# A change to a kernel

A Trainium2 kernel in raw Bass. Each change is traced through the code before it is run; then its result is given, and at the end why.

## The inputs

From the reference program:

~~~python
D_MODEL = 1024
BATCH = 1
SEQ = 256
DEPTH = 1
DEC_BATCH = 1
DEC_SEQ = 2048
PAST_LEN = 256
GRID_W = 64
N_HEADS_A = 8
HEAD_DIM = 64
W_A = N_HEADS_A * HEAD_DIM
W_B = 512
CONV_K = 31
CONV_PAD = CONV_K // 2
WIN_R_MAX = 8
WIN_C = 16
EPS = 1e-6
PROJ_SPLITS = (W_A, 2 * W_A, 3 * W_A, 4 * W_A, 4 * W_A + 2 * W_B, 4 * W_A + 3 * W_B)
D_IN = 4 * W_A + 3 * W_B + 2 * D_MODEL
kernel_name = "gated_natten_conformer_prefix_diffusion"
_drawn_inputs = setup_inputs
def setup_inputs(seed: int = 0) -> dict:
    key = jax.random.key(seed)
    ks = jax.random.split(key, 20)
    n = jax.random.normal
    f32 = jnp.float32
    return {
        "x_prompt": n(ks[0], (BATCH, SEQ, D_MODEL), f32),
        "x_sample": n(ks[1], (DEC_BATCH, DEC_SEQ, D_MODEL), f32),
        "cache_k": n(ks[2], (DEC_BATCH, DEPTH, PAST_LEN, N_HEADS_A, HEAD_DIM), f32),
        "cache_v": n(ks[3], (DEC_BATCH, DEPTH, PAST_LEN, N_HEADS_A, HEAD_DIM), f32),
        "c": n(ks[4], (DEC_BATCH, D_MODEL), f32),
        "c_ctx": n(ks[5], (D_MODEL,), f32),
        "rms_g": 1.0 + 0.1 * n(ks[6], (DEPTH, D_MODEL), f32),
        "w_ada": 0.5 * D_MODEL ** -0.5 * n(ks[7], (DEPTH, D_MODEL, 3 * D_MODEL), f32),
        "b_ada": 0.01 * n(ks[8], (DEPTH, 3 * D_MODEL), f32),
        "w_in": D_MODEL ** -0.5 * n(ks[9], (DEPTH, D_MODEL, D_IN), f32),
        "b_in": 0.01 * n(ks[10], (DEPTH, D_IN), f32),
        "rel_bias": 0.1 * n(ks[11], (DEPTH, N_HEADS_A, 2 * WIN_R_MAX - 1, 2 * WIN_C - 1), f32),
        "dw_w": CONV_K ** -0.5 * n(ks[12], (DEPTH, CONV_K, W_B), f32),
        "dw_b": 0.01 * n(ks[13], (DEPTH, W_B), f32),
        "ln_g": 1.0 + 0.1 * n(ks[14], (DEPTH, W_B), f32),
        "ln_b": 0.01 * n(ks[15], (DEPTH, W_B), f32),
        "w_proj_a": W_A ** -0.5 * n(ks[16], (DEPTH, W_A, D_MODEL), f32),
        "w_proj_b": W_B ** -0.5 * n(ks[17], (DEPTH, W_B, D_MODEL), f32),
        "w_out": D_MODEL ** -0.5 * n(ks[18], (DEPTH, D_MODEL, D_MODEL), f32),
        "final_g": 1.0 + 0.1 * n(ks[19], (D_MODEL,), f32),
    }
def setup_inputs(seed=0):
    import zlib
    import numpy as np
    out = dict(_drawn_inputs(seed))
    spreads = {}
    factors = {'cache_k': 8.0,
     'cache_v': 7.398,
     'b_ada': 4.474,
     'b_in': 6.309,
     'rel_bias': 64.0,
     'dw_b': 8.0,
     'ln_g': 7.644,
     'ln_b': 64.0}
    for name, (base, spread) in spreads.items():
        noise = np.random.default_rng([zlib.crc32(name.encode()), seed]).standard_normal(out[name].shape)
        drawn = base * np.exp(spread * noise) if base else spread * noise
        out[name] = __import__('jax').numpy.asarray(drawn.astype(out[name].dtype))
    for name, factor in factors.items():
        out[name] = (out[name] * factor).astype(out[name].dtype)
    return out
~~~

## The kernel

This version passes the check below. Parts that the changes do not touch are left out, as marked.

~~~python
from contextlib import ExitStack
import numpy as np
import concourse.bass as bass
from concourse import mybir
F32 = mybir.dt.float32
F32R = mybir.dt.float32r
BF16 = mybir.dt.bfloat16
ALU = mybir.AluOpType
ACT = mybir.ActivationFunctionType
AX_X = mybir.AxisListType.X
ds = bass.ds
P = 128
D = 1024
KC = D // P
LAT, CTX = 2048, 256
TOK = LAT + CTX
HEADS, DH = 8, 64
WA = WB = 512
# ... lines 19 to 21 left out
EPS = 1e-6
# ... lines 23 to 28 left out
R_BIN, R_DWB, R_LNG, R_LNB, R_RMS, R_BADA, R_C = 0, 44, 48, 52, 56, 64, 88
# ... lines 30 to 56 left out
        kind = blocks[n][0]
# ... lines 58 to 72 left out
def modulation(nc, io, cst, hT_hi, hT_lo):
# ... lines 74 to 77 left out
    for u, (kind, n, c) in enumerate(units):
        if kind not in ("sk", "ck"):
# ... lines 80 to 85 left out
    for u, (kind, n, c) in enumerate(units):
        if kind not in ("v", "glu"):
            n_act += 1
            on_act[u] = n_act
        if kind in dve_kinds:
# ... lines 91 to 95 left out
    for u, (kind, n, c) in enumerate(units):
        if kind in ("gate", "glu"):
# ... lines 98 to 106 left out
        if kind in split_kinds:
# ... lines 108 to 110 left out
        if kind in ("q", "k", "ck", "v"):
# ... lines 112 to 119 left out
    for u, (kind, n, c) in enumerate(units):
# ... lines 121 to 126 left out
    taps_at, at = {}, 0
# ... lines 128 to 150 left out
    io.gate = nc.dram_tensor("gate_rows_dram", (2, D), F32, kind="Internal").ap()
    io.q_hi, io.q_lo = (nc.dram_tensor(f"q_{h}_rows", (WA, TOK), F32, kind="Internal").ap() for h in ("hi", "lo"))
    io.k_hi, io.k_lo = (nc.dram_tensor(f"k_{h}_rows", (WA, KW), F32, kind="Internal").ap() for h in ("hi", "lo"))
    io.mem = mem = nc.sbuf_base - 2 * KC * HT_W * 4 - 4 * D
    used = [0]
    def put(name, shape, dtype=F32, at=None):
# ... lines 157 to 160 left out
        return nc.alloc_sbuf_tensor_at(name, shape, dtype, offset=mem + at), at
    io.stack = ctx = ExitStack()
    sem = lambda n: ctx.enter_context(nc.semaphore(n))
    h_hi, h_lo, hi_at, lo_at = {}, {}, {}, {}
    for c, (_, w) in enumerate(CHUNKS):
        h_hi[c], hi_at[c] = put(f"h_hi{c}", [P, KC, w], F32R)
        h_lo[c], lo_at[c] = put(f"h_lo{c}", [P, KC, w], F32R)
    w_hi, _ = put("w_hi", [P, 3, KC, P], F32R)
    w_lo, _ = put("w_lo", [P, 3, KC, P], F32R)
    raw, _ = put("w_raw", [P, 2, KC, P])
    ostg, out_at = put("out_stage", [P, 3, 512])
    ohi, _ = put("out_hi", [P, 3, 512], F32R, at=out_at)
    hf, hf_at = put("h_f32", [P, 3, 512])
    olo, _ = put("out_lo", [P, 3, 512], F32R, at=hf_at)
    silu_c, _ = put("silu_c", [P, 2 * KC])
    ssum, _ = put("ssum", [P, 18])
    tmp, _ = put("rms_tmp", [P, 4])
    rstd, _ = put("rstd", [P, 18])
    half, _ = put("minus_half", [P, 4])
    scale1, _ = put("scale1", [P, KC, 2], at=out_at + 1024)
    bias1, _ = put("scale_bias1", [P, KC], at=out_at + 1024 + 64)
    ones, _ = put("ones_col", [P, 1])
    u_buf, u_at = put("glu_out", [P, UW])
    acc, acc_at = put("conv_acc", [P, 2, 776])
    vbias, _ = put("v_bias", [P, WA])
    square = nc.alloc_sbuf_tensor_at("square", [P, D], BF16, offset=mem + u_at + 16384)
    rows, _ = put("param_rows", [P, P], at=out_at)
    c_rows, _ = put("cond_rows", [2 * KC, P], at=out_at + 512)
    taps, _ = put("tap_rows", [P, P], at=out_at + 1536)
# ... lines 190 to 192 left out
    ada_row, _ = put("ada_row", [2, 2, 512], at=out_at + 2048)
    table_pad, _ = put("table_pad", [HEADS, BT], at=hi_at[4])
    wgate, _ = put("w_gate", [P, KC, 256], at=u_at)
    ck, _ = put("cache_keys", [P, 2, WA], at=u_at)
    gacc, _ = put("gate_acc", [P, 2, 256], at=acc_at)
    grow, _ = put("gate_row", [1, 2, 256], at=acc_at + 2048)
    gbias, _ = put("gate_bias", [1, 2, 256], at=acc_at + 4096)
    io.banks = banks = ctx.enter_context(nc.psum_tensor("banks", [P, 8, 512], F32))
# ... lines 201 to 204 left out
    ident_in, rows_in, c_in, x_in = sem("ident_in"), sem("rows_in"), sem("c_in"), [sem(f"x_in{c}") for c in range(5)]
    ada_in, gate_in, gb_in, vb_in = [sem(f"ada_in{i}") for i in range(4)], sem("gate_in"), [sem("gate_bias_in0"), sem("gate_bias_in1")], sem("vb_in")
    tab_zero, tab_in, tab_out = sem("tab_zero"), sem("tab_in"), sem("tab_out")
    turned, cols_out, silu_done, ada_mm, mod_done = sem("turned"), sem("cols_out"), sem("silu_done"), sem("ada_turned"), sem("mod_done")
    ada_sum, ada_out = sem("ada_sum"), sem("ada_out")
    half_set, ones_set, sq_done, rms_done, xn_done = sem("half_set"), sem("ones_set"), sem("sq_done"), sem("rms_done"), sem("xn_done")
    tr_done, hf_done, hi_done, lo_done = sem("tr_done"), sem("hf_done"), sem("h_hi_done"), sem("h_lo_done")
    w_in, w_hid, w_lod = [sem("w_in0"), sem("w_in1")], sem("w_hi_done"), sem("w_lo_done")
    mm, ev_act, ev_dve = sem("unit_mm"), sem("evac_act"), sem("evac_dve")
    out_d, conv_d = [sem(f"out_dma{s}") for s in range(3)], [sem("conv_dma0"), sem("conv_dma1")]
    u_pad, tap_done = sem("u_pad"), sem("tap_done")
    gacc_done, gmm_done, grow_done, grow_out = sem("gate_acc_done"), sem("gate_mm"), sem("gate_row_done"), sem("gate_row_out")
    gchain = sem("gate_chain")
    low_d, ck_in, full_done = [sem(f"low_dma{s}") for s in range(3)], sem("ck_in"), sem("k_full")
# ... lines 219 to 234 left out
        col = blocks[n][1]
# ... lines 236 to 282 left out
        for u, (kind, n, c) in enumerate(units):
# ... lines 284 to 349 left out
    def front_pool(pool):
        pool.memset(half[:], -0.5).then_inc(half_set, 1)
        pool.wait_ge(half_set, 1)
        tiles = 0
        for j, c in enumerate(PREP):
# ... lines 355 to 357 left out
            pool.wait_ge(sq_done, tiles)
            if j:
                pool.wait_ge(rms_done, 2 * j)
            pool.tensor_scalar(tmp[:, 0:w], ssum[:, t], 1.0 / D, EPS, ALU.mult, ALU.add).then_inc(rms_done, 1)
            pool.wait_ge(rms_done, 2 * j + 1)
            pool.tensor_tensor(rstd[:, t], tmp[:, 0:w], half[:, 0:w], ALU.pow).then_inc(rms_done, 1)
    def front_act(act):
# ... lines 365 to 371 left out
        def squares(c):
            act.wait_ge(x_in[c], 16)
            for t in range(CHUNKS[c][1] // P):
                if sq[0]:
                    act.wait_ge(sq_done, sq[0])
                act.activation(square[:], xs[c][:, t], ACT.Square,
                               accum_out=ssum[:, 4 * c + t:4 * c + t + 1]).then_inc(sq_done, 1)
                sq[0] += 1
        def high(n):
            act.wait_ge(w_in[n % 2], 16 * (n // 2 + 1))
            if n >= 3:
                act.wait_ge(mm, last_unit[n - 3] + 1)
            scale = -DH ** -0.5 if blocks[n][0] == "q" else 1.0
            act.activation(w_hi[:, n % 3], raw[:, n % 2], ACT.Copy, scale=scale).then_inc(w_hid, 1)
        def modulate(s):
# ... lines 387 to 393 left out
            act.activation(hf[:, s % 3, 0:w], psX[:, s % 3, 0:w], ACT.Identity,
                           bias=cst.shift[:, k, g:g + 1], scale=cst.scale[:, k, g:g + 1]).then_inc(hf_done, 1)
        def evict(u):
# ... lines 397 to 402 left out
            act.wait_ge(mm, u + 1)
# ... lines 404 to 416 left out
            if kind == "ck":
                act.activation(ohi[:, s, 0:w], src, ACT.Copy).then_inc(ev_act, 1)
            elif kind == "sk":
                act.activation(ostg[:, s, 0:w], src, ACT.Copy).then_inc(ev_act, 1)
# ... lines 421 to 457 left out
    def front_dve(dve):
# ... lines 459 to 471 left out
        dve.tensor_scalar(cst.qbias[:], cst.cols[:, 0:4], -DH ** -0.5, None, ALU.mult).then_inc(cols_out, 1)
        dve.tensor_scalar(bias1[:], cst.cols[:, R_BADA + KC:R_BADA + 2 * KC], 1.0, None, ALU.add).then_inc(cols_out, 1)
# ... lines 474 to 479 left out
        def low(n):
            dve.wait_ge(w_hid, n + 1)
            scale = -DH ** -0.5 if blocks[n][0] == "q" else 1.0
            dve.scalar_tensor_tensor(w_lo[:, n % 3], raw[:, n % 2], scale, w_hi[:, n % 3].bitcast(F32), ALU.mult,
                                     ALU.subtract).then_inc(w_lod, 1)
        def coefficients(i):
# ... lines 486 to 492 left out
            dve.tensor_tensor(cst.shift[:, k], ps_ada[i % 2][:, 0],
                              wide(cst.cols[:, R_BADA + 2 * i:R_BADA + 2 * i + 2]), ALU.add).then_inc(mod_done, 1)
            dve.wait_ge(mod_done, 3 * i + 1)
            dve.tensor_tensor(cst.scale[:, k], scale1[:, k], wide(cst.cols[:, R_RMS + 2 * i:R_RMS + 2 * i + 2]),
                              ALU.mult).then_inc(mod_done, 1)
# ... lines 498 to 549 left out
        def gate_bias(g):
# ... lines 551 to 554 left out
            dve.tensor_tensor(grow[:], psG[0:1].rearrange("p (e n) -> p e n", e=2),
                              gbias[:, g % 2].unsqueeze(1).to_broadcast([1, 2, 256]), ALU.add).then_inc(grow_done, 1)
        for u in range(12, len(units)):
            kind, n, c = units[u]
            col = blocks[n][1]
            if kind == "v":
# ... lines 561 to 565 left out
                dve.wait_ge(mm, u + 1)
                vcol = slice(col - V0, col - V0 + 256)
                dve.tensor_tensor(ostg[:, s, 256 * (c % 2):256 * (c % 2) + 256], ps[:, u % 4, 0:256],
                                  vbias[:, vcol], ALU.add).then_inc(ev_dve, 1)
# ... lines 570 to 587 left out
            if kind == "glu":
# ... lines 589 to 595 left out
                dve.wait_ge(mm, u + 1)
                dve.wait_ge(ev_act, on_act[gate_unit[u]])
                dve.scalar_tensor_tensor(u_buf[:, at:at + w], ps[:, u % 4, 0:w], cst.cols[:, col // P:col // P + 1],
                                         hf[:, sigs[u] % 3, 0:w], ALU.add, ALU.mult).then_inc(ev_dve, 1)
# ... lines 600 to 633 left out
    def front_pe(pe):
# ... lines 635 to 639 left out
        def ada_products(i, kcs):
# ... lines 641 to 644 left out
            for kc in kcs:
                last = pe.matmul(ps_sum[i % 2], sc[:, kc], wada[i][:, :, kc], start=(kc == 0), stop=(kc == KC - 1))
            if kcs[-1] == KC - 1:
                last.then_inc(ada_sum, 1)
        def turn_row(i):
            pe.wait_ge(ada_out, i + 1)
            for h in range(2):
                for m in range(2):
                    at = 256 * h + P * m
                    last = pe.transpose(ps_ada[i % 2][:, h, m], ada_row[:, i % 2, at:at + P], cst.ident[0:2, 0:2])
            last.then_inc(ada_mm, 1)
# ... lines 656 to 670 left out
        def products(u, k):
            kind, n, c = units[u]
            s = n % 3
            first, last = k == 0, k == KC - 1
            if kind == "v":
                e, at = (4, P * c - LAT) if P * c >= LAT else (c // 4, P * (c % 4))
                tok = slice(at, at + P)
# ... lines 678 to 687 left out
            if last:
                op.then_inc(mm, 1)
        def turn_keys(u):
# ... lines 691 to 699 left out
            tr.then_inc(mm, 1)
# ... lines 701 to 731 left out
        for u in range(12, len(units)):
# ... lines 733 to 738 left out
            if u in gates_due:
                g = gates_due[u]
                pe.wait_ge(gacc_done, 2 * g + 2)
                if g == 0:
                    pe.wait_ge(sq_done, 18)
# ... lines 744 to 748 left out
    io.front = (front_sync, front_pool, front_act, front_dve, front_pe)
    io.za_stored = za_stored
    io.front_stored, io.qkv_stored, io.unit_mm, io.units_of_part = (
        front_stored, qkv_stored, mm, [spot(nb - 1, c) + 1 for c in range(4)])
    io.ev_act, io.ev_dve, io.all_units, io.all_act, io.all_dve = ev_act, ev_dve, len(units), n_act, n_dve
# ... lines 754 to 756 left out
BANDS = [(0, 12, 0), (4, 16, 1), (12, 16, 1), (20, 12, 2)]
SETS = [(0, 24, 0), (8, 32, 1), (24, 32, 1), (40, 24, 2)]
# ... lines 759 to 761 left out
BT = 24 * BW_C
# ... lines 763 to 765 left out
TPH = LT + CTX // P
NG = 3
NT = HEADS * TPH
# ... lines 769 to 789 left out
def attend(nc, io, cst):
    ctx = io.stack
    sem = lambda n: ctx.enter_context(nc.semaphore(n))
    used = [0]
    def put(name, shape, dtype=F32):
        at = used[0]
        used[0] = (at + int(np.prod(shape[1:])) * 4 + 31) // 32 * 32
        return nc.alloc_sbuf_tensor_at(name, shape, dtype, offset=io.mem + at)
# ... lines 798 to 807 left out
    io.scores_at = used[0]
# ... lines 809 to 813 left out
    io.attn_end, io.room = 181280, nc.sbuf_top - io.mem
    assert used[0] <= io.attn_end
    banks = io.banks
# ... lines 817 to 819 left out
    qk_in, v_in, win_in = [sem("qk_in0"), sem("qk_in1")], [sem("v_in0"), sem("v_in1")], sem("win_in")
    mask_in, z_in, zero_set = sem("mask_in"), [sem("z_in0"), sem("z_in1")], sem("zero_set")
    col_done, tab_done = sem("cols_done"), sem("tables_done")
    s_mm, red, exp_done = sem("scores_mm"), sem("minima"), sem("exp_done")
    tr_done, pt_dve, pt_act, pv_done, z_scaled = (sem("probs_turned"), sem("pt_dve"), sem("pt_act"), sem("pv_done"),
                                                  sem("z_scaled"))
    inv_done, wide_done, y_done, y_out = sem("inv_done"), sem("inv_spread"), sem("y_done"), [sem("y_out0"), sem("y_out1")]
# ... lines 827 to 830 left out
    def keys_of(buf, n, i):
        if i >= LT:
            return None, buf[n % 2][:, LAT:TOK]
        kr0, nr, _ = BANDS[i // 4]
        kc0, w, _ = SETS[i % 4]
# ... lines 836 to 841 left out
    def wait_bank(pe, bank):
        if bank >= 4:
            pe.wait_ge(exp_done, NT)
        elif bank == 3:
            pe.wait_ge(tail_stage.lin_done, 4)
        elif bank == 2:
            pe.wait_ge(y_done, PPH * HEADS)
        else:
            pe.wait_ge(pt_dve, NT)
            pe.wait_ge(pt_act, NT)
# ... lines 852 to 856 left out
        at = LAT // 2 * part + 512 * half
        return rows, slice(at, at + 512), slice(512 * part, 512 * part + 512)
    def store_y(sp, n, part):
        sp.wait_ge(y_done, PPH * n + Y_PARTS[part][1])
        for half in range(2):
            rows, tok, at = y_rows(n, half, part)
            sp.dma_start(io.ya[rows, tok], y_sb[DH * half:DH * half + DH, n % 2, at]).then_inc(y_out[n % 2], 16)
    def store_last_y(sp):
        store_y(sp, HEADS - 1, 2)
    def wait_y_stored(sp):
        for u in range(2):
            sp.wait_ge(y_out[u], 96 * HEADS // 2)
    io.wait_bank, io.store_last_y, io.wait_y_stored = wait_bank, store_last_y, wait_y_stored
    tail_stage = tail(nc, io, cst)
# ... lines 871 to 880 left out
    def _(sp):
# ... lines 882 to 914 left out
        def load_z(n):
            if n >= 2:
                sp.wait_ge(y_done, PPH * (n - 1))
            for half in range(2):
                for part in range(3):
                    rows, tok, at = y_rows(n, half, part)
# ... lines 921 to 944 left out
        sp.wait_ge(y_out[0], 96 * HEADS // 2)
        sp.wait_ge(y_out[1], 96 * (HEADS // 2 - 1) + 32)
        tail_stage.load_ya(sp, 0)
        store_y(sp, HEADS - 1, 1)
        for done in (s_mm, pv_done, red, exp_done):
            sp.wait_ge(done, NT)
        tail_stage.sync(sp)
    @block.tensor
    def _(pe):
# ... lines 954 to 993 left out
        def weigh_values(k):
            m = 2 * k
            n = BODY[m][0]
            if m % TPH == 0:
                pe.wait_ge(v_in[n % 2], 288 * (n // 2 + 1))
            pe.wait_ge(wide_done, k + 1)
            if k:
                pe.wait_ge(y_done, k)
            pe.transpose(ps_inv, inv_wide[:, k % 2].rearrange("p e d -> p (e d)"), cst.ident[:])
            pe.wait_ge(pt_act, m + 2)
            pe.wait_ge(pt_dve, m + 2)
            both = [values_of(m), values_of(m + 1)]
            for j in range(max(len(b) for b in both)):
                for e in range(2):
                    if j < len(both[e]):
                        rows, slot, v = both[e][j]
                        last = j == len(both[e]) - 1
                        op = pe.matmul(ps_o[DH * e:DH * e + DH], v, pT[0:rows, (m + e) % 4, slot], start=(j == 0), stop=last)
                        if last:
                            op.then_inc(pv_done, 1)
        scores(0)
        scores(1)
        for m in range(NT + 1):
            if m < NT:
# ... lines 1018 to 1027 stand in the diff
        def soften(m):
            n, i = BODY[m]
            nk = n_keys(i)
            if m % TPH == 0:
# ... lines 1032 to 1035 left out
            if nk:
                off = T_OFF[BANDS[i // 4][2], SETS[i % 4][2]]
                dve.tensor_tensor_reduce(s_sb[:, m % 2, 0:nk + CTX], ps_s[m % 2][:, 512 - nk:768],
                                         tables[n % 2][:, off:off + nk + CTX], 1.0, 3e38, ALU.add, ALU.min,
# ... lines 1040 to 1058 left out
        def gate_out(k):
            n, at = divmod(k, PPH)
            if at == 0:
                dve.wait_ge(z_in[n % 2], 96 * (n // 2 + 1))
                if n >= 2:
                    dve.wait_ge(y_out[n % 2], 96 * (n // 2))
# ... lines 1065 to 1075 left out
            dve.tensor_tensor(scaled, i_t, z, ALU.mult).then_inc(z_scaled, 1)
            dve.wait_ge(z_scaled, k + 1)
            dve.tensor_tensor(y, o, scaled, ALU.mult).then_inc(y_done, 1)
        soften(0)
        soften(1)
        for m in range(NT + 2):
            if m < NT:
# ... lines 1083 to 1087 left out
            if m + 2 < NT:
                soften(m + 2)
            tail_stage.early_dve(dve, m)
        tail_stage.dve(dve)
    @block.scalar
    def _(act):
        front_act(act)
        def exponents(m):
# ... lines 1096 to 1103 left out
            act.activation(p_sb[:, m % 2, 0:nk + CTX], src, ACT.Exp, bias=stat[:, m % 4, 0:1], scale=-1.0,
                           accum_out=sums[:, m % 4:m % 4 + 1]).then_inc(exp_done, 1)
        def copy_rest(m):
# ... lines 1107 to 1112 left out
            act.activation(pT[:, m % 4, 3 + first:6], ps_t[1][:, first:3], ACT.Copy).then_inc(pt_act, 1)
        def spread(k):
# ... lines 1115 to 1117 left out
            act.activation(inv_wide[:, k % 2], inv[:, k % 2].unsqueeze(2).to_broadcast([P, 2, DH]), ACT.Copy).then_inc(wide_done, 1)
# ... lines 1119 to 1129 left out
    def _(pool):
# ... lines 1131 to 1135 left out
        def bias_tables(n):
# ... lines 1137 to 1145 left out
            for ct, (c0, w) in enumerate(COL_TYPES):
                pool.tensor_tensor(win_c[:, ct, 0:16 * w].rearrange("p (r c) -> p r c", c=w),
                                   cmask[:, ct, 0:w].unsqueeze(1).to_broadcast([P, 16, w]), win[:, :, c0:c0 + w],
                                   ALU.subtract).then_inc(col_done, 1)
            pool.wait_ge(col_done, 3 * n + 3)
            for (rt, ct), off in T_OFF.items():
                (r0, nr), w = ROW_TYPES[rt], COL_TYPES[ct][1]
                op = pool.tensor_tensor(tables[u][:, off:off + nr * w].rearrange("p (r c) -> p r c", c=w),
                                        win_c[:, ct, w * r0:w * (r0 + nr)].rearrange("p (r c) -> p r c", c=w),
                                        rmask[:, rt, 0:nr].unsqueeze(2).to_broadcast([P, nr, w]), ALU.add)
# ... lines 1156 to 1163 left out
        for n in range(1, HEADS):
            bias_tables(n)
            if n in (3, 5):
                tail_stage.early_pool(pool, [n - 3, n - 2])
        tail_stage.pool(pool)
MC = [(0, 256), (256, 512), (768, 512), (1280, 512), (1792, 512)]
NTOK = TOK // P
TILE_CHUNK = [0, 0] + [c for c in range(1, 5) for _ in range(4)]
RING = [4, 5, 0, 1, 2, 3]
OUT_BANKS = [6, 7, 4, 5, 0, 1, 2, 3]
OUT_TILES = list(range(14, NTOK)) + list(range(14))
OUT_UNITS = [(p, h) for p in range(NTOK) for h in range(2)]
M_UNITS = [(0, o, b) for e in range(0, 8, 2) for o, b in ((e, 0), (e + 1, 0), (e, 1), (e + 1, 1))]
M_UNITS += [(c, o, b) for c in range(1, 5) for o in range(8) for b in range(2)]
M_AT = {u: n for n, u in enumerate(M_UNITS)}
XR = 5
# ... lines 1180 to 1183 left out
def tail(nc, io, cst):
    T = Tail()
    ctx = io.stack
    sem = lambda n: ctx.enter_context(nc.semaphore(n))
    size = lambda shape: (int(np.prod(shape[1:])) * 4 + 31) // 32 * 32
    def at(name, shape, where, dtype=F32):
        return nc.alloc_sbuf_tensor_at(name, shape, dtype, offset=io.mem + where)
    def split_pair(name, shape, where):
        n = size(shape)
        return (at(name + "_hi", shape, where, F32R), at(name + "_lo", shape, where + n, F32R),
                at(name + "_raw", shape, where + n))
    F0 = io.attn_end
    wp_hi, wp_lo, wp_raw = split_pair("wp", [P, 8, 8, P], 0)
    G0_AT = 8 * D * 4
    ln_at = io.scores_at
    Y_AT = ln_at + 18432
    X_AT = Y_AT + 32768
    y_hi, y_lo, y_raw = {}, {}, {}
    for c, (_, w) in enumerate(MC):
# ... lines 1203 to 1208 left out
    var_eps, rstd, shift = (at(n, [P, 2, 1], stats + 96 + 32 * i) for i, n in enumerate(("ln_var", "ln_rstd", "ln_shift")))
    half = at("ln_half", [P, 1], stats + 192)
    cv, zb, normed, act_sb = (at(n, s, ln_at + 4096 * i) for i, (n, s) in enumerate((
        ("cv_in", [P, 2, 4, P]), ("zb_in", [P, 2, 4, P]), ("normed", [P, 2, WB]), ("ln_silu", [P, 2, 4, P]))))
    zb1 = at("zb_second", [P, 4, 256], ln_at + 4096)
# ... lines 1214 to 1216 left out
    part = at("gated_b", [P, 2, 512], g_at + 12288)
    m_raw = at("m_sum", [P, MR, 512], g_at + 16384)
    assert g_at + 24576 <= F0, (g_at, F0)
    banks = io.banks
# ... lines 1221 to 1227 stand in the diff
        mo_hi[c], mo_lo[c] = at(f"mo{c}_hi", [P, KC, w], hi_at, F32R), at(f"mo{c}_lo", [P, KC, w], lo_at, F32R)
# ... lines 1229 to 1236 stand in the diff
    cv0_in, cv_in, zb0_in, zb_in = sem("cv0_in"), [sem("cv_in0"), sem("cv_in1")], sem("zb0_in"), [sem("zb_in0"), sem("zb_in1")]
    weights_in, wp_hid, wp_lod = [sem(f"weights_in{o}") for o in range(8)], sem("wp_hid"), sem("wp_lod")
    rows_in, ya_hid, ya_lod = [sem(f"rows_in{c}") for c in range(5)], sem("ya_hid"), sem("ya_lod")
    half_set, t_in, bn_done, mv_done, rs_done, sh_done = (sem(n) for n in (
        "half_set_t", "ln_t_in", "ln_bn", "ln_mv", "ln_rs", "ln_sh"))
    n_done, t_back, lin_done, act_done, yb_done, yb_hid, yb_lod = (sem(n) for n in (
        "ln_n", "ln_back", "ln_lin", "ln_act", "yb_done", "yb_hid", "yb_lod"))
    g_in, mm, g_done, m_done, m_hid, m_lod = ([sem(f"g_in{i}") for i in range(3)], sem("proj_mm"), sem("gated"),
                                              sem("m_done"), sem("m_hid"), sem("m_lod"))
    m_out = [sem(f"m_out{i}") for i in range(MR)]
    mo_hid, mo_lod = sem("mo_hid"), sem("mo_lod")
# ... lines 1248 to 1254 stand in the diff
    def ln_bank(lt, back):
        return banks[:, 3] if lt < 4 else banks[:, 7 if back else 6]
    def yb_count(lt):
        return lt // 2 + 1 if lt < 4 else lt - 1
# ... lines 1259 to 1269 left out
    def load_wp(sp):
        for o in range(8):
            for j, src in enumerate((io.w_proj_a, io.w_proj_b)):
# ... lines 1273 to 1275 left out
        col, w = MC[c]
# ... lines 1277 to 1286 left out
    def load_gates(sp, og):
        c, o = divmod(og, 8)
        col, w = MC[c]
        if og >= 3:
            sp.wait_ge(g_done, M_AT[(og - 3) // 8, (og - 3) % 8, 1] + 1)
        for j in range(2):
            row = G0 + D * j + P * o
# ... lines 1294 to 1296 left out
        col, w = MC[c]
        sp.wait_ge(m_done, og + 1)
        sp.dma_start(io.m[P * o:P * o + P, col:col + w], m_raw[:, og % MR, 0:w]).then_inc(m_out[og % MR], 16)
    def load_mo(sp, c):
        col, w = MC[c]
        for r in range(MR):
# ... lines 1303 to 1309 stand in the diff
        lat, con = (io.x_sample, io.x_prompt) if inp else (io.y_sample, io.y_prompt)
        return con[P * (t - LT):P * (t - LT) + P] if t >= LT else lat[P * t:P * t + P]
    def load_x(sp, p):
        if p >= XR:
            sp.wait_ge(y_out[p % XR], 16 * (p // XR))
        sp.dma_start(x_t[p % XR][:], rows_of(p, True)).then_inc(x_in[p % XR], 16)
    def tail_sync(sp):
# ... lines 1317 to 1323 left out
        for og in range(40):
            c, o = divmod(og, 8)
            s = 2 * o + 1
            if c:
                for i, (lt, _, _) in enumerate(turns(c)):
                    if i >= 2:
                        _, a, b = turns(c)[i - 2]
# ... lines 1331 to 1334 left out
            if 1 <= c < 4 and o == 0:
                if c >= 2:
                    sp.wait_ge(mm, 16 * c)
# ... lines 1338 to 1346 left out
            if c == 4 and o < 4:
                sp.wait_ge(mm, 64)
                load_wo(sp, o)
            if c < 3 and o in (5, 6):
# ... lines 1351 to 1360 stand in the diff
                load_x(sp, 0)
            if c < 4:
                store_m(sp, og)
# ... lines 1364 to 1367 left out
        sp.wait_ge(mm, 80)
        load_mo(sp, 0)
        sp.wait_ge(g_done, 80)
        sp.wait_ge(m_done, 40)
# ... lines 1372 to 1378 stand in the diff
                load_x(sp, p + XR)
            if p == 3:
                sp.wait_ge(mm2, 8)
                load_mo(sp, 2)
# ... lines 1383 to 1390 stand in the diff
            if lt:
                pe.wait_ge(lin_done, lt)
        else:
# ... lines 1394 to 1402 left out
    def turn_back(pe, lt):
# ... lines 1404 to 1406 left out
        elif lt > 4:
            pe.wait_ge(act_done, lt - 4)
        for b in range(4):
# ... lines 1410 to 1418 stand in the diff
                pe.wait_ge(yb_lod, yb_count(last_tile(c)))
            if c == 0:
                pe.wait_ge(wp_lod, o + 1)
# ... lines 1422 to 1425 left out
            out = banks[:, RING[n % 6], 0:w]
            for k in range(4):
# ... lines 1428 to 1430 left out
                last = pe.matmul(out, wp_lo[:, o, kk], y_hi[c][:, kk], start=False, stop=(k == 3))
            last.then_inc(mm, 1)
            for lt, a, b in turns(c):
                if s == b:
                    turn_back(pe, lt)
            for lt, a, b in turns(c):
                if s == a:
                    turn_in(pe, lt)
        for i, (p, h) in enumerate(OUT_UNITS):
            t = OUT_TILES[p]
            c = TILE_CHUNK[t]
            tok = P * (t - first_tile(c))
            pe.wait_ge(wo_lod, 4 * h + 4)
            if p >= 4:
                pe.wait_ge(mo_lod, p - 3)
            if i >= 8:
                pe.wait_ge(z_done, i - 7)
            elif i >= 2:
                pe.wait_ge(g_done, 80)
# ... lines 1450 to 1462 stand in the diff
        if 1 <= lt < 4:
            act.wait_ge(t_back, lt)
        elif lt >= 6:
            act.wait_ge(t_back, lt - 1)
        dst = normed0[:] if lt < 4 else normed[:, lt % 2]
        act.activation(dst, ln_bank(lt, False), ACT.Identity, bias=shift[:, lt % 2], scale=rstd[:, lt % 2]).then_inc(n_done, 1)
    def back(act, lt):
# ... lines 1470 to 1472 left out
        for b in range(4):
            src = ln_bank(lt, True)[:, P * b:P * b + P]
            dst = cv_pair[lt // 2][:, b, P * (lt % 2):P * (lt % 2) + P] if lt < 4 else act_sb[:, lt % 2, b]
            op = act.activation(dst, src, ACT.Identity if lt < 4 else ACT.Silu, bias=cst.cols[:, R_LNB + b:R_LNB + b + 1],
                                scale=cst.cols[:, R_LNG + b:R_LNG + b + 1])
# ... lines 1478 to 1481 left out
    def yb_parts(lt):
        c = TILE_CHUNK[lt]
        if lt < 4:
            return cv_pair[lt // 2][:], c, slice(0, 256)
        tok = P * (lt - first_tile(c))
        return act_sb[:, lt % 2], c, slice(tok, tok + P)
    def yb_high(act, lt):
        src, c, tok = yb_parts(lt)
        act.wait_ge(yb_done, yb_count(lt))
        act.activation(y_hi[c][:, 4:8, tok], src, ACT.Copy).then_inc(yb_hid, 1)
    def ya_high(act, c, j):
        act.wait_ge(rows_in[c], 16)
        act.activation(y_hi[c][:, 2 * j:2 * j + 2], y_raw[c][:, 2 * j:2 * j + 2], ACT.Copy).then_inc(ya_hid, 1)
    def wp_high(act, o):
        act.wait_ge(weights_in[o], 32)
# ... lines 1497 to 1504 stand in the diff
        t = OUT_TILES[p]
        c = TILE_CHUNK[t]
        return c, slice(P * (t - first_tile(c)), P * (t - first_tile(c)) + P)
    def mo_high(act, p):
        c, tok = mo_part(p)
        act.wait_ge(rows_in[c], 32)
        if c == 2:
            act.wait_ge(mm2, 8)
        if c == 3:
# ... lines 1514 to 1520 stand in the diff
            if n == 1:
                yb_high(act, 2)
            if c == 4 and branch:
                act.wait_ge(m_done, 32 + o + 1)
                act.activation(mo_hi[4][:, o], m_raw[:, o % MR], ACT.Copy).then_inc(m_hid, 1)
            for lt, a, b in turns(c):
# ... lines 1527 to 1533 left out
                ya_high(act, c + 1, (s - 8) // 3)
            if c == 4 and s in WO_AT:
                wo_high(act, WO_AT.index(s))
        for i, (p, h) in enumerate(OUT_UNITS):
# ... lines 1538 to 1548 stand in the diff
        dve.wait_ge(bn_done, lt + 1)
        dve.bn_aggr(mv[:, lt % 2], bn[:, lt % 2]).then_inc(mv_done, 1)
    def shift_of(dve, lt):
        dve.wait_ge(rs_done, 2 * lt + 2)
        if lt >= 2:
            dve.wait_ge(n_done, lt - 1)
        dve.scalar_tensor_tensor(shift[:, lt % 2], mv[:, lt % 2, 0:1], -1.0, rstd[:, lt % 2], ALU.mult, ALU.mult).then_inc(sh_done, 1)
    def gate_yb(dve, lt):
        src, c, tok = yb_parts(lt)
# ... lines 1558 to 1565 left out
        dve.tensor_tensor(src, src, z, ALU.mult).then_inc(yb_done, 1)
    def yb_low(dve, lt):
        src, c, tok = yb_parts(lt)
        dve.wait_ge(yb_hid, yb_count(lt))
        dve.tensor_tensor(y_lo[c][:, 4:8, tok], src, y_hi[c][:, 4:8, tok].bitcast(F32), ALU.subtract).then_inc(yb_lod, 1)
    def ya_low(dve, c, j):
        dve.wait_ge(ya_hid, 2 * c + j + 1)
        k = slice(2 * j, 2 * j + 2)
        dve.tensor_tensor(y_lo[c][:, k], y_raw[c][:, k], y_hi[c][:, k].bitcast(F32), ALU.subtract).then_inc(ya_lod, 1)
    def wp_low(dve, o):
        dve.wait_ge(wp_hid, o + 1)
# ... lines 1577 to 1584 stand in the diff
    def mo_low(dve, p):
        c, tok = mo_part(p)
        dve.wait_ge(mo_hid, p - 3)
        dve.tensor_tensor(mo_lo[c][:, :, tok], mo_raw[c][:, :, tok], mo_hi[c][:, :, tok].bitcast(F32), ALU.subtract
                          ).then_inc(mo_lod, 1)
# ... lines 1590 to 1595 stand in the diff
                    dve.wait_ge(m_out[og % MR], 16 * (og // MR))
                elif og >= 32 + MR:
                    dve.wait_ge(m_lod, og - 31 - MR)
            dve.wait_ge(mm, n + 1)
# ... lines 1600 to 1602 left out
            dve.tensor_tensor(dst, banks[:, RING[n % 6], 0:w], gates[:, og % 3, branch, 0:w], ALU.mult
                              ).then_inc(g_done, 1)
            if branch:
                dve.wait_ge(g_done, n + 1)
                dve.tensor_tensor(m_raw[:, og % MR, 0:w], m_raw[:, og % MR, 0:w], part[:, og % 2, 0:w], ALU.add
# ... lines 1608 to 1612 left out
            if n == 2:
                yb_low(dve, 2)
            for lt, a, b in turns(c):
                if s == b + 2:
# ... lines 1617 to 1633 stand in the diff
            if h == 0:
                dve.wait_ge(x_in[p % XR], 16 * (p // XR + 1))
            dve.wait_ge(mm2, i + 1)
            dve.tensor_tensor(bank, bank, gate_bc[:, 0 if OUT_TILES[p] >= LT else 1, col], ALU.mult).then_inc(sc_done, 1)
            dve.wait_ge(sc_done, i + 1)
# ... lines 1639 to 1648 stand in the diff
            pool.wait_ge(n_done, lt - 1)
        pool.tensor_scalar(var_eps[:, lt % 2], mv[:, lt % 2, 1:2], EPS, None, ALU.add).then_inc(rs_done, 1)
        pool.wait_ge(rs_done, 2 * lt + 1)
        pool.tensor_tensor(rstd[:, lt % 2], var_eps[:, lt % 2], half[:], ALU.pow).then_inc(rs_done, 1)
    def tail_pool(pool):
        for lt in range(4, NTOK):
# ... lines 1655 to 1664 stand in the diff
    def early_pe(pe, m):
        for lt, d in pair_steps(m):
            if d == 0:
                turn_in(pe, lt)
            if d == 3:
                turn_back(pe, lt)
    def early_dve(dve, m):
        for lt, d in pair_steps(m):
            if d == 0:
                stats_of(dve, lt)
            if d == 1:
                shift_of(dve, lt)
        if m - 1 - TPH * 7 in WP_AT:
            wp_low(dve, WP_AT.index(m - 1 - TPH * 7))
        if m == NT - 2:
            ya_low(dve, 0, 0)
            ya_low(dve, 0, 1)
        if m == NT:
            gate_yb(dve, 0)
        if m == NT + 1:
            yb_low(dve, 0)
    def early_act(act, m):
        for lt, d in pair_steps(m):
# ... lines 1688 to 1693 left out
        if m == NT - 3:
            ya_high(act, 0, 0)
            ya_high(act, 0, 1)
        if m == NT - 1:
            silu_pair(act, 0)
        if m == NT:
            yb_high(act, 0)
            silu_pair(act, 1)
    def early_pool(pool, lts):
        if 0 in lts:
            pool.memset(half[:], -0.5).then_inc(half_set, 1)
            pool.memset(half2[:], -0.5).then_inc(half_set, 1)
            pool.wait_ge(half_set, 2)
        for lt in lts:
            ln_rstd(pool, lt)
    T.sync, T.pe, T.act, T.dve, T.pool = tail_sync, tail_pe, tail_act, tail_dve, tail_pool
# ... lines 1710 to 1717 left out
IN_NAMES = ["x_prompt", "x_sample", "cache_k", "cache_v", "c", "c_ctx", "rms_g", "w_ada", "b_ada", "w_in", "b_in",
            "rel_bias", "dw_w", "dw_b", "ln_g", "ln_b", "w_proj_a", "w_proj_b", "w_out", "final_g"]
OUTS = [("y_prompt", (CTX, D)), ("y_sample", (LAT, D)), ("state_k", (CTX, WA)), ("state_v", (CTX, WA))]
class Arrays:
    pass
def build(nc, io):
    io.proj = nc.dram_tensor("proj", (D_IN, TOK), F32, kind="Internal").ap()
    io.v = nc.dram_tensor("v_tokens", (TOK, WA), F32, kind="Internal").ap()
    io.conv = nc.dram_tensor("conv", (WB, TOK), F32, kind="Internal").ap()
    io.ya = nc.dram_tensor("ya", (WA, TOK), F32, kind="Internal").ap()
    io.m = nc.dram_tensor("merged", (D, TOK), F32, kind="Internal").ap()
    io.table = nc.dram_tensor("shifted_bias", (HEADS, QC, ST), F32, kind="Internal").ap()
# ... lines 1730 to 1736 left out
        cst.shift, cst.scale = sb("shift", [P, KC, 2]), sb("scale", [P, KC, 2])
# ... lines 1738 to 1752 left out
    arrays, io = {}, Arrays()
# ... lines 1754 to 1774 left out
~~~

## The check

Each version is built for the chip and then run in the instruction-level simulator with its race detector on. The run must end, and the outputs must be finite and agree with the reference within bounds. A version can fail by a data race, a semaphore race, a deadlock, NaN or inf, wrong values, a read of memory that it has not written, or a refusal by the build. The simulator fills memory that was never written with NaN and refuses most reads of bytes that still belong to an earlier tile. The race detector takes semaphore waits and drains, with what follows from them, as order. Queue order serves between TensorE's matmuls and transposes, except in the row-tile case below; on another engine it does not order a compute instruction's write after an earlier compute instruction's read, whatever the distance. It also counts as data races, when nothing orders them, two engines on one PSUM bank and 32-partition quadrant, reads included; two matmuls from different row tiles of one tiling mode into one bank and quadrant; and two Pool instructions in which different Q7 cores both read or both write the same 16 partitions, the cores being counted from each operand's start partition. A wait on an engine's compute instruction covers its earlier compute instructions. Most reads of SBUF or PSUM bytes last written under another tensor's name are refused, padding included.

## Change 1, to the kernel above

~~~diff
--- before.py
+++ after.py
@@ -1018,10 +1018,10 @@
                 turn_probs(m)
             if m + 2 < NT:
                 scores(m + 2)
-            if m >= 2 and m % 2 == 0:
+            if 2 <= m < NT and m % 2 == 0:
                 weigh_values(m // 2 - 1)
             tail_stage.early_pe(pe, m)
-        tail_stage.pe(pe)
+        tail_stage.pe(pe, lambda: weigh_values(NT // 2 - 1))
     @block.vector
     def _(dve):
         front_dve(dve)
@@ -1221,7 +1221,7 @@
     wo_hi, wo_lo, wo_raw = {}, {}, {}
     for h, where in enumerate((X_AT, X_AT + 16384, X_AT + 16384, 32768, 0, 0)):
         kind, dtype = (("hi", F32R), ("lo", F32R), ("raw", F32))[h % 3]
-        (wo_hi, wo_lo, wo_raw)[h % 3][h // 3] = at(f"wo{h // 3}_{kind}", [P, KC, 512], where, dtype)
+        (wo_hi, wo_lo, wo_raw)[h % 3][h // 3] = at(f"wo{h // 3}_{kind}", [P, 4, KC, P], where, dtype)
     mo_hi, mo_lo, mo_raw = {}, {}, {}
     for c, hi_at, lo_at in ((4, F0, ln_at), (0, 49152, 57344), (1, Y_AT, Y_AT + 16384), (2, F0, ln_at), (3, 16384, 49152)):
         w = MC[c][1]
@@ -1229,8 +1229,8 @@
         mo_raw[c] = at(f"mo{c}_raw", [P, KC, w], lo_at)
     x_t = [at(f"x_out{i}", [P, D], w) for i, w in enumerate((65536, g_at + 4096, g_at + 8192, g_at, g_at + 12288))]
     square = nc.alloc_sbuf_tensor_at("z_square", [P, 512], BF16, offset=io.mem + ln_at + 16384)
-    ssum, tot, var, rs = (at(n, s, ln_at + 16384 + 1024 + 160 * i) for i, (n, s) in enumerate((
-        ("z_ssum", [P, NTOK, 2]), ("z_total", [P, NTOK]), ("z_var", [P, NTOK]), ("z_rstd", [P, NTOK]))))
+    ssum, var, rs = (at(n, s, ln_at + 16384 + 1024 + 160 * i) for i, (n, s) in enumerate((
+        ("z_ssum", [P, NTOK, 2]), ("z_var", [P, NTOK]), ("z_rstd", [P, NTOK]))))
     fg, gate_bc = at("final_g", [P, D], F0 + 16384), at("gate_rows", [P, 2, D], F0 + 16384 + 4096)
     half2 = at("z_half", [P, 1], stats + 224)
     assert stats + 256 <= io.room and 65536 + 4096 <= ln_at
@@ -1248,7 +1248,7 @@
     wo_hid, wo_lod = sem("wo_hid"), sem("wo_lod")
     x_in, const_in, act_pair = [sem(f"xo_in{i}") for i in range(XR)], sem("const_in"), sem("act_pair")
     mm2, sc_done, z_done, sq_done, r_done, fin_done = (sem(n) for n in ("out_mm", "scaled", "z_done", "z_sq", "z_rs", "y_fin"))
-    y_out = [sem(f"yo{i}") for i in range(XR)]
+    y_out, half_done = [sem(f"yo{i}") for i in range(XR)], half_set
     def turns(c):
         j = [(2, 4, 8), (3, 9, 13)] if c == 0 else [(i, 1 + 3 * i, 4 + 3 * i) for i in range(4)]
         return [(first_tile(c + 1) + i, a, b) for i, a, b in j] if c < 4 else []
@@ -1303,7 +1303,7 @@
             sp.wait_ge(m_out[r], 16 * 8 // MR * (c + 1))
         sp.dma_start(mo_raw[c][:], io.m[:, col:col + w].rearrange("(k p) t -> p k t", p=P)).then_inc(rows_in[c], 16)
     def load_wo(sp, p):
-        sp.dma_start(wo_raw[p // 4][:, :, P * (p % 4):P * (p % 4) + P], io.w_out[:, P * p:P * p + P]
+        sp.dma_start(wo_raw[p // 4][:, p % 4], io.w_out[:, P * p:P * p + P]
                      .rearrange("(k p) n -> p k n", p=P)).then_inc(weights_in[p], 16)
     def rows_of(p, inp):
         t = OUT_TILES[p]
@@ -1351,10 +1351,9 @@
                 load_cv(sp, first_tile(c + 2) + o - 5)
             if c < 3 and o in (6, 7):
                 load_zb(sp, first_tile(c + 2) + o - 6)
-            if c == 4 and o == 4:
-                sp.wait_ge(mm, 72)
-                for p in range(4, 8):
-                    load_wo(sp, p)
+            if c == 4 and 1 <= o < 5:
+                sp.wait_ge(mm, 64 + 2 * o)
+                load_wo(sp, 3 + o)
             if c == 4 and o == 1:
                 sp.dma_start(fg[:], io.final_g.partition_broadcast(P)).then_inc(const_in, 16)
                 sp.dma_start(gate_bc[:], io.gate.partition_broadcast(P)).then_inc(const_in, 16)
@@ -1372,7 +1371,7 @@
         load_x(sp, 3)
         load_x(sp, 4)
         load_mo(sp, 1)
-        for p in range(NTOK):
+        for p in range(NTOK - 1):
             sp.wait_ge(fin_done, p + 1)
             sp.dma_start(rows_of(p, False), x_t[p % XR][:]).then_inc(y_out[p % XR], 16)
             if p + XR < NTOK:
@@ -1383,8 +1382,13 @@
             if p == 5:
                 sp.wait_ge(mm2, 12)
                 load_mo(sp, 3)
+        p = NTOK - 1
+        sp.wait_ge(half_done, 4)
+        sp.dma_start(rows_of(p, False)[:, 0:512], x_t[p % XR][:, 0:512]).then_inc(y_out[p % XR], 16)
+        sp.wait_ge(fin_done, p + 1)
+        sp.dma_start(rows_of(p, False)[:, 512:D], x_t[p % XR][:, 512:D]).then_inc(y_out[p % XR], 16)
         for i in range(XR):
-            sp.wait_ge(y_out[i], 16 * len(range(i, NTOK, XR)))
+            sp.wait_ge(y_out[i], 16 * (len(range(i, NTOK, XR)) + (1 if i == p % XR else 0)))
     def turn_in(pe, lt):
         if lt < 4:
             pe.wait_ge(cv0_in, 32)
@@ -1410,9 +1414,11 @@
             src = normed0[:, P * b:P * b + P] if lt < 4 else normed[:, lt % 2, P * b:P * b + P]
             tr = pe.transpose(ln_bank(lt, True)[:, P * b:P * b + P], src, cst.ident[:])
         tr.then_inc(t_back, 1)
-    def tail_pe(pe):
+    def tail_pe(pe, last_values):
         for n, (c, o, branch) in enumerate(M_UNITS):
             s, w = n % 16, MC[c][1]
+            if n == 2:
+                last_values()
             if s == 0:
                 pe.wait_ge(ya_lod, 2 * c + 2)
             if s == (1 if c else 2):
@@ -1450,13 +1456,13 @@
             else:
                 pe.wait_ge(n_done, NTOK)
                 pe.wait_ge(act_done, NTOK - 4)
-            out = banks[:, OUT_BANKS[i % 8]]
+            out = banks[:, OUT_BANKS[i % 8]].rearrange("p (j n) -> p j n", n=P)
             for k in range(KC):
                 if p < 4:
                     pe.wait_ge(m_lod, k + 1)
-                pe.matmul(out, mo_hi[c][:, k, tok:tok + P], wo_hi[h][:, k], start=(k == 0), stop=False)
-                pe.matmul(out, mo_hi[c][:, k, tok:tok + P], wo_lo[h][:, k], start=False, stop=False)
-                last = pe.matmul(out, mo_lo[c][:, k, tok:tok + P], wo_hi[h][:, k], start=False, stop=(k == KC - 1))
+                pe.matmul(out, mo_hi[c][:, k, tok:tok + P], wo_hi[h][:, :, k], start=(k == 0), stop=False)
+                pe.matmul(out, mo_hi[c][:, k, tok:tok + P], wo_lo[h][:, :, k], start=False, stop=False)
+                last = pe.matmul(out, mo_lo[c][:, k, tok:tok + P], wo_hi[h][:, :, k], start=False, stop=(k == KC - 1))
             last.then_inc(mm2, 1)
     def norm(act, lt):
         act.wait_ge(sh_done, lt + 1)
@@ -1497,8 +1503,7 @@
         act.activation(wp_hi[:, o], wp_raw[:, o], ACT.Copy).then_inc(wp_hid, 1)
     def wo_high(act, p):
         act.wait_ge(weights_in[p], 48)
-        col = slice(P * (p % 4), P * (p % 4) + P)
-        act.activation(wo_hi[p // 4][:, :, col], wo_raw[p // 4][:, :, col], ACT.Copy).then_inc(wo_hid, 1)
+        act.activation(wo_hi[p // 4][:, p % 4], wo_raw[p // 4][:, p % 4], ACT.Copy).then_inc(wo_hid, 1)
     def tile_at(i):
         return i // 2 + 2 if i >= 4 and i % 2 == 0 and i // 2 + 2 < NTOK else None
     def mo_part(p):
@@ -1514,7 +1519,7 @@
             act.wait_ge(mm2, 12)
         act.activation(mo_hi[c][:, :, tok], mo_raw[c][:, :, tok], ACT.Copy).then_inc(mo_hid, 1)
     WP_AT = [4, 6, 7, 9, 10, 12, 14, 15]
-    WO_AT = [3, 5, 6, 7, 10, 12, 13, 14]
+    WO_AT = [3, 5, 6, 7, 9, 10, 12, 13]
     def tail_act(act):
         for n, (c, o, branch) in enumerate(M_UNITS):
             s = n % 16
@@ -1538,11 +1543,16 @@
             act.wait_ge(z_done, i + 1)
             if i:
                 act.wait_ge(sq_done, i)
-            act.activation(square[:], x_t[p % XR][:, 512 * h:512 * h + 512], ACT.Square, accum_out=ssum[:, p, h:h + 1]
+            act.activation(square[:], x_t[p % XR][:, 512 * h:512 * h + 512], ACT.Square, scale=D ** -0.5, accum_out=ssum[:, p, h:h + 1]
                            ).then_inc(sq_done, 1)
             q = tile_at(i)
             if q:
                 mo_high(act, q)
+        p = NTOK - 1
+        x = x_t[p % XR][:, 0:512]
+        act.wait_ge(half_done, 3)
+        act.wait_ge(r_done, 2 * p + 2)
+        act.activation(x, x, ACT.Copy, scale=rs[:, p:p + 1]).then_inc(half_done, 1)
     def stats_of(dve, lt):
         dve.wait_ge(t_in, lt + 1)
         dve.bn_stats(bn[:, lt % 2], ln_bank(lt, False)).then_inc(bn_done, 1)
@@ -1577,8 +1587,8 @@
         dve.tensor_tensor(wp_lo[:, o], wp_raw[:, o], wp_hi[:, o].bitcast(F32), ALU.subtract).then_inc(wp_lod, 1)
     def wo_low(dve, p):
         dve.wait_ge(wo_hid, p + 1)
-        h, col = p // 4, slice(P * (p % 4), P * (p % 4) + P)
-        dve.tensor_tensor(wo_lo[h][:, :, col], wo_raw[h][:, :, col], wo_hi[h][:, :, col].bitcast(F32), ALU.subtract).then_inc(wo_lod, 1)
+        h, j = p // 4, p % 4
+        dve.tensor_tensor(wo_lo[h][:, j], wo_raw[h][:, j], wo_hi[h][:, j].bitcast(F32), ALU.subtract).then_inc(wo_lod, 1)
     def m_low(dve, o):
         dve.wait_ge(m_hid, o + 1)
         dve.tensor_tensor(mo_lo[4][:, o], m_raw[:, o % MR], mo_hi[4][:, o].bitcast(F32), ALU.subtract).then_inc(m_lod, 1)
@@ -1590,6 +1600,10 @@
     def tail_dve(dve):
         for n, (c, o, branch) in enumerate(M_UNITS):
             s, og, w = n % 16, 8 * c + o, MC[c][1]
+            for lt, a, b in turns(c):
+                if s == a:
+                    stats_of(dve, lt)
+                    shift_of(dve, lt)
             if branch == 0:
                 dve.wait_ge(g_in[og % 3], 32 * (og // 3 + 1))
                 if MR <= og < 32 + MR:
@@ -1617,17 +1631,18 @@
                     yb_low(dve, lt)
                 if s == b + 1:
                     gate_yb(dve, lt)
-                if s == a:
-                    stats_of(dve, lt)
-                    shift_of(dve, lt)
             if c < 4 and s in (9, 12):
                 ya_low(dve, c + 1, (s - 9) // 3)
             if c == 4 and s - 1 in WO_AT:
                 wo_low(dve, WO_AT.index(s - 1))
         m_low(dve, 7)
         dve.wait_ge(const_in, 32)
+        def final_last(p):
+            x, fg2 = x_t[p % XR], fg[:, 512:D]
+            dve.wait_ge(r_done, 2 * p + 2)
+            dve.scalar_tensor_tensor(x[:, 512:D], x[:, 512:D], rs[:, p:p + 1], fg2, ALU.mult, ALU.mult).then_inc(fin_done, 1)
         def final(p):
-            dve.wait_ge(r_done, 3 * p + 3)
+            dve.wait_ge(r_done, 2 * p + 2)
             dve.scalar_tensor_tensor(x_t[p % XR][:], x_t[p % XR][:], rs[:, p:p + 1], fg[:], ALU.mult, ALU.mult).then_inc(fin_done, 1)
         for i, (p, h) in enumerate(OUT_UNITS):
             bank, col = banks[:, OUT_BANKS[i % 8]], slice(512 * h, 512 * h + 512)
@@ -1639,10 +1654,15 @@
             dve.tensor_tensor(x_t[p % XR][:, col], bank, x_t[p % XR][:, col], ALU.add).then_inc(z_done, 1)
             if i and OUT_UNITS[i - 1][1]:
                 final(OUT_UNITS[i - 1][0])
+            if i == len(OUT_UNITS) - 2:
+                x = x_t[p % XR]
+                dve.wait_ge(sq_done, i + 1)
+                dve.wait_ge(z_done, i + 1)
+                dve.tensor_tensor(x[:, 0:512], x[:, 0:512], fg[:, 0:512], ALU.mult).then_inc(half_done, 1)
             q = tile_at(i)
             if q:
                 mo_low(dve, q)
-        final(NTOK - 1)
+        final_last(NTOK - 1)
     def ln_rstd(pool, lt):
         pool.wait_ge(mv_done, lt + 1)
         if lt >= 2:
@@ -1655,10 +1675,8 @@
             ln_rstd(pool, lt)
         for t in range(NTOK):
             pool.wait_ge(sq_done, OUT_UNITS.index((t, 1)) + 1)
-            pool.tensor_tensor(tot[:, t:t + 1], ssum[:, t, 0:1], ssum[:, t, 1:2], ALU.add).then_inc(r_done, 1)
-            pool.wait_ge(r_done, 3 * t + 1)
-            pool.tensor_scalar(var[:, t:t + 1], tot[:, t:t + 1], 1.0 / D, EPS, ALU.mult, ALU.add).then_inc(r_done, 1)
-            pool.wait_ge(r_done, 3 * t + 2)
+            pool.tensor_scalar(var[:, t:t + 1], ssum[:, t, 0:1], ssum[:, t, 1:2], EPS, ALU.add, ALU.add).then_inc(r_done, 1)
+            pool.wait_ge(r_done, 2 * t + 1)
             pool.tensor_tensor(rs[:, t:t + 1], var[:, t:t + 1], half2[:], ALU.pow).then_inc(r_done, 1)
     def pair_steps(m):
         return [(lt, m - PAIR_AT[lt // 2] - 5 * (lt % 2)) for lt in range(4)]
~~~

### Trace

1. The hunks, in the diff's order.
   - PE attention loop: `weigh_values(71)` (NT = 8·18 = 144) leaves m = 144 and goes to `tail_pe` as `last_values`, before unit n = 2.
   - `wo_*` shape changes from `[P, KC, 512]` to `[P, 4, KC, P]`, 16384 bytes either way.
   - `tot` is dropped; `ssum`, `var`, `rs` are repacked.
   - `half_done` becomes another name for `half_set`.
   - `load_wo` destination changes; tiles 4..7 load one by one after mm 66, 68, 70, 72.
   - SP stores the last tile in two halves.
   - Output matmuls take 3-D operands.
   - `WO_AT` moves earlier; the ACT Square takes a scale.
   - ACT scales the first half of the last tile; DVE multiplies it by `fg` first.
   - `stats_of`/`shift_of` move to the head of a DVE unit.
   - Pool issues two instructions per tile, so `r_done` is 2 per tile.

2. Late `weigh_values(71)`: can units 0 and 1 depend on it? Unit 0 waits `ya_lod` 2. That comes from `ya_low` at DVE m = NT-2, on rows loaded after `y_out[1]` reaches 96·3+32, so only part 0 of head 7 is needed. `wp_lod` 1 and 2 come from `WP_AT` entries 4 and 6, long before. The `yb_lod` wait for c = 0 is at s = 2, after `last_values()`. No cycle arises there.

3. Do units 0 and 1 hit a bank in use? RING gives banks 4 and 5, whose printed rule is `pe.wait_ge(exp_done, NT)`. Units 2 and 3 use banks 0 and 1 (pt waits), unit 4 bank 2 (`y_done` 72), and all three follow the late call. The lines 1422 to 1425 that invoke `wait_bank` are left out; the function's rules match the new order.

4. Could the tail overwrite pT or V before the late read? SP holds `tail_stage.sync` behind `pv_done` NT. DVE's y for k = 71 needs pv_done before its tail units. ACT's first tail action, `yb_high(act, 2)`, waits on DVE's `yb_done` 2. The late matmuls still wait `wide_done` 72, `pt_act` and `pt_dve` 144, and `y_done` 71. `early_pe` only concerns bank 3 transposes, guarded by their own waits, and at m = 144 it issues none.

5. `wo` aliasing: wo1_raw and wo1_lo lie at 0, and wo1_hi at 32768. Slot j takes bytes 4096j to 4096j+4095, exactly `wp_hi[:, j]`, and in wo1_hi exactly `wp_lo[:, j]`. Load p = 3+o at o = 1..4 has j = o-1. Its last reader is unit (4, o-1, 1), index 64+2(o-1)+1, so mm = 64+2o is exactly enough. For o = 1 that is mm 66, for o = 4 mm 72. `wo_high` waits `weights_in[p]` 48, so its write over wp_lo inherits that order. wo_lo over wo_raw stays slot by slot and element by element.

6. Does the earlier `WO_AT` block anyone? ACT at s = 9, 10, 12, 13 needs mm 66, 68, 70, 72. PE needs only older ring entries (g_done n-5), and DVE at s = 10 has already issued `g_done` for unit 74 before `wo_low(4)`. SP gate loads in iterations 33 to 36 wait at most for g_done of that order: `load_gates(36)` wants 68 and `load_gates(39)` wants 74. If og+3 is what each iteration loads (those lines are left out), all are reached. Nothing circular follows.

7. Output matmul: `wo_hi[h][:, :, k]` is [128, 4, 128] with step 1024 elements, and `out` is the bank seen as [128, 4, 128]; column 128j+n matches `io.w_out[:, P*p...]`. That is 512 columns in one bank. Partition stays dim 0.

8. Moved statistics: at s = a DVE now waits `t_in` before issuing g of unit n. PE issues `turn_in` after unit n, which needs g_done about n-5 and, at s = 1, also `yb_lod`, given in an earlier DVE unit. For c ≥ 1, a = 1, 4, 7, 10 and b = 4, 7, 10, 13. At s = 7 PE runs `turn_back` for b = 7, which needs `act_done` of the tile turned back at s = 4; the DVE work behind that ends by s = 6. SP's `store_m` waits m_done for s = 7, while the data for `turn_in` at s = 7 reuses a slot freed at s = 1. The exact load lines are left out.

9. At c = 0, s = 9, `stats_of(5)` now precedes `gate_yb(4)`. `turn_in(5)` needs a free bank 6, thus norm(4), which precedes tile 4's `turn_back` at s = 8; it does not need yb of tile 4. `shift_of(5)` needs Pool's rs and n_done 4. The reversal is safe.

10. Did the old position supply order for `bn`, `mv`, `shift`? `t_in` follows mm n+1 on PE, so that wait is covered. The g_done wait of an earlier odd unit covers the reads of tile lt-2. `shift` keeps its `n_done` wait.

11. Pool: with scale 1/32, ssum halves sum to the mean square; var = s0+s1+EPS, then pow -0.5. `ssum[:, t, 1:2]` is a [P,1] scalar of the same fp32 type; the Trainium skill does not restrict it on Pool. Waits 2t+1 and consumers 2p+2 agree. Offsets ln_at+17408, +160, +320 hold 144, 72, 72 bytes, below Y_AT at ln_at+18432.

12. `half_set` reuse: Pool gives 2 and waits 2. DVE's third comes at i = 34, well after DVE consumed rstd produced behind that Pool wait, so it cannot satisfy the wait ≥ 2. ACT waits 3 then gives 4; SP waits 4. Each value has one possible set of increments.

13. Last tile: p = 17, x_t[2]. At i = 34 DVE waits sq_done 35 and z_done 35, then multiplies half 0. ACT waits 3 and r_done 36 and writes half 0. DVE `final_last` waits r_done 36, which follows sq_done 36, and writes half 1. SP stores half 0 after 4 and half 1 after fin_done 18. y_out[2] ends at 16·5 = 80, the value awaited (4+1). The Trainium skill says scale may be a per-partition pointer operand, which the ACT Copy uses.

14. Weighing: no printed line yields a fault. The riskiest new access is the load of wo tiles 4..7 over wp_hi while chunk 4 still runs; `sp.wait_ge(mm, 64 + 2 * o)` closes it. The residual risk is a cycle through left-out SP or ACT lines around the moved statistics. A pass is the forecast.

Verdict before the run: it passes the check (chance of passing: 83 in 100).

### Result

The version passed the check. It also gave the right result on a Trainium2 chip.

## Why change 1 passed

A near version failed with a data race:

~~~text
RaceCondition: Single-core race (core 0)
READ(x_out2_182) without proper synchronization with prior op WRITE(x_out2_182) which is DVE instruction #1711, but this READ is only synchronized with DVE instructions through #1710. The current op is SDMA packets on HWDGE queue of SP (qSPDynamicHW) engines 0,1,2,3,4,5,6,7,8,9,10,11,12,13,14,15 (#907 on engine 0).
Prior Instruction I-16989 : DVE TensorTensor wait:S[z_done]>=35 out=[dt.float32@x_out2_182_set:[[1024, 128], [1, 512]]] in=[dt.float32@x_out2_182_set:[[1024, 128], [1, 512]], dt.float32@final_g_189_set:[[1024, 128], [1, 512]]] op=AluOpType.mult  update:S[half_set_t]++1
[cut]
~~~

From that version to this one:

~~~diff
--- before.py
+++ after.py
@@ -1384,5 +1384,5 @@
                 load_mo(sp, 3)
         p = NTOK - 1
-        sp.wait_ge(half_done, 2)
+        sp.wait_ge(half_done, 4)
         sp.dma_start(rows_of(p, False)[:, 0:512], x_t[p % XR][:, 0:512]).then_inc(y_out[p % XR], 16)
         sp.wait_ge(fin_done, p + 1)
@@ -1551,5 +1551,5 @@
         p = NTOK - 1
         x = x_t[p % XR][:, 0:512]
-        act.wait_ge(half_done, 1)
+        act.wait_ge(half_done, 3)
         act.wait_ge(r_done, 2 * p + 2)
         act.activation(x, x, ACT.Copy, scale=rs[:, p:p + 1]).then_inc(half_done, 1)
~~~

The easiest place to break is the aliased counter, `half_done = half_set`. `early_pool` already raises it to 2 with two memsets, so the DVE multiply of half 0 brings it to 3 and the ACT Copy to 4. By the code, SP must therefore wait for 4 before storing half 0 of `x_t[2]`.

In the near version SP waited for 2, a value that the Pool memsets alone supply, so the wait ordered nothing. The message names both sides: the write is the DVE TensorTensor I-16989 (`final_g`, `update:S[half_set_t]++1`, DVE #1711), and the read is an SDMA transfer on SP's queue. SP was synchronized only through DVE #1710. That is likely `final(16)`, known from the loop's last `fin_done` wait of 17; the multiply comes right after it. The store could also precede ACT's Copy, a pair the message does not name.

ACT's changed wait, 1 to 3, guards less: its Square at i = 35 waits `z_done` 36, an add issued on DVE after the multiply, and the stated check lets a wait cover an engine's earlier instructions.

The `wo` overlay holds through `sp.wait_ge(mm, 64 + 2 * o)`: the last reader of slot o-1 is unit 63+2o.

The trace in hindsight. The forecast was right. Step 12 decided it: Pool 2, DVE 3, ACT 4, against waits of 3 and 4. Step 13 followed both halves of tile 17 through to `fin_done` 18 and `y_out[2]` 80, and step 5 closed the `wo` overlay. Steps 6 and 8 assumed PE's ring wait and the SP load order, and step 4 the `pv_done` wait in `gate_out`, all in left-out lines; the pass settles those for the simulator, and the chip run gave the right result. Step 14 named the `wo` loads as riskiest, while the near version failed at the counter.

To carry over. When a change reuses a semaphore under a second name, add up every increment already made on it and check that each new wait threshold exceeds that base and includes the producer it is meant to follow.
